# A change to a kernel

A Trainium2 kernel in Tile. Each change is traced through the code before it is run; then its result is given, and at the end why.

## The inputs

From the reference program:

~~~python
D_MODEL = 1024
BATCH = 1
SEQ = 256
DEPTH = 2
F32 = jnp.float32
PLE_DIM = 256
EPS = 1e-6
NEG = -1e30
TINY = 1e-30
SSD_W = D_MODEL
SSD_HEAD_DIM = 64
SSD_H = SSD_W // SSD_HEAD_DIM
SSD_G = 2
SSD_HG = SSD_H // SSD_G
SSD_N = 128
SSD_CONV = 5
SSD_XBC = SSD_W + 2 * SSD_G * SSD_N
SSD_CHUNK = 64
HG_W = D_MODEL
HG_HEAD_DIM = 128
HG_H = HG_W // HG_HEAD_DIM
HG_CHUNK = 16
ML_W = D_MODEL
ML_HEAD_DIM = 128
ML_H = ML_W // ML_HEAD_DIM
ML_CHUNK = 64
N_BRANCH = 3
D_FF = 2816
FFN_CONV = 3
IN_SIZES = (SSD_W, SSD_XBC, 2 * SSD_H,
            HG_W, 2 * HG_W, HG_W, HG_W,
            ML_W, ML_W, ML_W, 2 * ML_H, 2 * ML_H, ML_W,
            N_BRANCH * D_MODEL)
N_IN = sum(IN_SIZES)
DEPTH_2 = 1
MIX_WIDTH = D_MODEL
ATTN_WIDTH = MIX_WIDTH // 2
POOL_WIDTH = MIX_WIDTH - ATTN_WIDTH
N_DIFF_HEADS = 4
DIFF_HEAD_DIM = ATTN_WIDTH // (2 * N_DIFF_HEADS)
DIFF_VALUE_DIM = 2 * DIFF_HEAD_DIM
ROT_DIM = DIFF_HEAD_DIM // 4
ROPE_THETA = 500000.0
Q_BLOCK = 128
TOP_K_IN_GROUP = 2
def setup_inputs(seed=0):
    out = dict(first_inputs(seed))
    for name, value in second_inputs(seed + 1).items():
        if name != "x":
            out[name + "_2"] = value
    return out
def setup_inputs(seed=0):
    import zlib
    import numpy as np
    out = dict(_drawn_inputs(seed))
    spreads = {}
    factors = {'ssd_d': 6.849,
     'ssd_norm_g': 3.826,
     'hg_lb_raw': 5.278,
     'hg_norm_g': 6.539,
     'ml_i_bias': 8.0,
     'ml_norm_g': 7.413,
     'norm_ffn_g': 2.998,
     'ffn_conv_b': 3.005,
     'norm1_g_2': 8.0,
     'lambda_q1_2': 8.0,
     'lambda_k1_2': 8.0,
     'lambda_q2_2': 3.501,
     'lambda_k2_2': 8.0,
     'subln_g_2': 8.0,
     'pool_scale_2': 4.29,
     'norm2_g_2': 6.824,
     'b_router_group_2': 8.0,
     'b_router_expert_2': 8.0,
     'final_g_2': 2.957}
    for name, (base, spread) in spreads.items():
        noise = np.random.default_rng([zlib.crc32(name.encode()), seed]).standard_normal(out[name].shape)
        drawn = base * np.exp(spread * noise) if base else spread * noise
        out[name] = jnp.asarray(drawn.astype(out[name].dtype))
    for name, factor in factors.items():
        out[name] = (out[name] * factor).astype(out[name].dtype)
    return out
~~~

## The kernel

This version passes the check below. Parts that the changes do not touch are left out, as marked.

~~~python
import math
from contextlib import ExitStack
import numpy as np
import concourse.bass as bass
import concourse.tile as tile
from concourse import mybir
from concourse._compat import with_exitstack
F32 = mybir.dt.float32
F32R = mybir.dt.float32r
BF = mybir.dt.bfloat16
U8 = mybir.dt.uint8
AF = mybir.ActivationFunctionType
OP = mybir.AluOpType
D = 1024
S = 256
T = 256
NH = 16
DEPTH = 2
N_FF = 22
UB = 8
# ... lines 21 to 27 stand in the diff
EPS = 1e-6
TINY = 1e-30
BIG = 1e30
VEC_L = [("mix_g", 8), ("conv_w", 60), ("conv_b", 12), ("ssd_d", 8), ("ssd_g", 8), ("hg_g", 8), ("ml_g", 8),
         ("ffn_g", 8), ("fconv_w", 132), ("fconv_b", 44), ("sbias", 1), ("alog", 32)]
VEC_G = [("lb", 32), ("fin_g", 8), ("b_ada", 48), ("n1_g", 8), ("subln", 1), ("pscale", 4), ("n2_g", 8),
         ("out_g", 8), ("b_r", 36), ("lam", 4), ("c", 8)]
N_EXP = 32
CAP = 64
LAMBDA_INIT = 0.8 - 0.6 * math.exp(-0.3 * 0)
def raw_unit(e, u):
    return u in RAW_UNITS and e < N_EXP - 1
def offsets(spec):
    out, at = {}, 0
# ... lines 42 to 45 left out
VO, NV = offsets(VEC_L)
# ... lines 47 to 62 left out
def consts():
# ... lines 64 to 69 left out
    for h in (1, 2, 4, 8, 16, 32, 64):
        lv.append(((r // (2 * h)) == (c // (2 * h))) & ((r // h) != (c // h)))
    return np.ascontiguousarray(cm), np.ascontiguousarray(np.stack(lv, 1).astype(f))
def consts2():
# ... lines 74 to 88 left out
    for w in (2, 4, 8, 16):
        left = w // 2
        n = np.clip(at + w - left, 0, S) - np.clip(at - left, 0, S)
        rc.append(np.broadcast_to(1.0 / n[None, :], (128, S)))
# ... lines 93 to 96 left out
SPLITS = [("z", 1024), ("xbc", 1536), ("dt", 32), ("gq", 1024), ("gf", 2048), ("gi", 1024), ("gg", 1024),
          ("mq", 1024), ("mk", 1024), ("mv", 1024), ("mi", 16), ("mf", 16), ("mo", 1024), ("gate", 3072)]
WO, _ = offsets(SPLITS)
def layer_order():
    o = [("small",) if n == "small" else ("S", n, a * 128, (b - a) * 128) for n, a, b in XZ]
# ... lines 102 to 113 left out
def pack_layer(i, l):
# ... lines 115 to 122 left out
    units, small = [], None
    for e in layer_order():
        if e[0] == "S":
            units.append(_units(_blocks(part(*e[1:]))))
        elif e[0] == "M":
            units.append(_moving(part(*e[1:])))
        elif e[0] == "R":
            units.append(_units(_blocks(rest[e[1]])))
        else:
            s = np.concatenate([part("dt", 0, 32), part("mi", 0, 16), part("mf", 0, 16)], 1)
            small = s.reshape(8, 128, 64).transpose(1, 0, 2).reshape(128, 512)
    return np.concatenate(units, 0), np.ascontiguousarray(small)
R_UNITS = {"brs": 8, "brh": 8, "brm": 8, "wout": 8, "up": 44, "down": 22, "ple": 2, "pleg": 8}
def layout(i):
    f = np.float32
    out = {}
    out["xT"] = np.ascontiguousarray(i["x"][0].T.reshape(8, 128, S).transpose(1, 0, 2))
    out["pT"] = np.ascontiguousarray(i["p"][:, 0].transpose(0, 2, 1).reshape(DEPTH, 2, 128, S).transpose(0, 2, 1, 3))
    vecs = []
    for l in range(DEPTH):
        c = {}
        c["mix_g"] = _cols(i["norm_mix_g"][l])
# ... lines 145 to 157 left out
        vecs.append(np.concatenate([c[n] for n, _ in VEC_L], 1))
# ... lines 159 to 167 left out
    out["vecG"] = np.ascontiguousarray(np.concatenate([g[n] for n, _ in VEC_G], 1))
# ... lines 169 to 186 left out
class Stream:
    def __init__(self, nc, pool, plan, n_raw=5, n_hi=5, n_lo=4, ahead=2):
        self.nc, self.pool, self.plan = nc, pool, plan
        self.n_raw, self.n_hi, self.n_lo, self.ahead = n_raw, n_hi, n_lo, ahead
        self.loaded, self.begun, self.done, self.at = 0, 0, 0, 0
        self.raw, self.hi, self.pair = {}, {}, {}
        self.blk, self.pos = None, UB
        self.ring, self.slot, self.deep = set(), None, 0
    def load(self):
        i = self.loaded
        _, ap, w = self.plan[i]
        if len(self.ring) < self.n_raw:
            t = self.pool.tile([128, UW], F32, name="w_raw", bufs=self.n_raw)
            self.ring.add(i)
        else:
            t = self.slot()
        self.nc.sync.dma_start(t[:, :w], ap)
        self.raw[i] = t
        self.loaded += 1
    def begin(self):
        i = self.begun
        self.begun += 1
        if not self.plan[i][0].startswith("f"):
            w = self.plan[i][2]
            hi = self.hi[i] = self.pool.tile([128, UW], F32R, name="w_hi", bufs=self.n_hi)
            self.nc.scalar.copy(hi[:, :w], self.raw[i][:, :w])
    def end(self):
# ... lines 214 to 218 left out
        if i not in self.hi:
            self.pair[i] = raw
            return
        hi = self.hi.pop(i)
        lo = self.pool.tile([128, UW], F32R, name="w_lo", bufs=self.n_lo)
        self.nc.vector.tensor_sub(lo[:, :w], raw[:, :w], hi[:, :w].bitcast(F32))
        self.pair[i] = (hi, lo)
    def get(self, name, ahead=None):
        i = self.at
        ahead = self.ahead if ahead is None else ahead
# ... lines 229 to 231 left out
        while True:
            while self.loaded < min(n, self.done + self.n_raw + self.deep):
                self.load()
# ... lines 235 to 242 left out
    def fill(self):
        while self.loaded < self.n_raw:
            self.load()
        for _ in range(self.ahead + 1):
            self.begin()
            self.end()
    def block(self, name):
        if self.pos == UB:
            self.blk, self.pos = self.get(name), 0
        hi, lo = self.blk
        sl = slice(self.pos * 128, self.pos * 128 + 128)
        self.pos += 1
        return hi[:, sl], lo[:, sl]
class Multi:
    def __init__(self, net, n, dt=F32):
        self.t = [net.slot(dt) for _ in range((n + 3) // 4)]
    def ch(self, c, n=1):
        o = (c % 4) * T
        return self.t[c // 4][:, o:o + n * T]
class Net:
    def __init__(self, ctx, tc, aps, dbg=None):
        self.tc, self.nc, self.aps, self.dbg = tc, tc.nc, aps, dbg or {}
# ... lines 265 to 272 left out
        for l in range(DEPTH):
            u = 0
            for e in layer_order():
                if e[0] == "small":
                    plan.append((f"small{l}", aps[f"wsm{l}"], 512))
                    continue
                n = R_UNITS[e[1]] if e[0] == "R" else e[3] // 128
                for _ in range(n):
                    plan.append((f"{e[1]}{l}", aps[f"wl{l}"][u], UW))
                    u += 1
        for n, a, b in (("u2", 0, 4), ("v2", 4, 8), ("q2", 8, 16), ("o2", 16, 24)):
            plan += [(n, aps["win2"][u], UW) for u in range(a, b)]
        for e in range(N_EXP + 1):
            if e < N_EXP:
                plan += [(f"e{e}", aps["moe"][e, u], UW) for u in range(8)]
            if e:
                plan += [(f"{'f' if raw_unit(e - 1, u) else 'd'}{e - 1}", aps["moe"][e - 1, u], UW) for u in range(8, 12)]
        self.st = Stream(nc, self.wp, plan)
        self.bgs, self.later, self.par = [], [], []
        self.n_slots = 0
        self.hooks = (2, 6)
        self.st.slot = self.slot
# ... lines 295 to 298 left out
    def tmp(self, name, cols, dt=F32, bufs=2):
        return self.act.tile([128, cols], dt, name=name, bufs=bufs)
    def slot(self, dt=F32):
        self.n_slots += 1
        return self.sp.tile([128, SLOT], dt, name=f"s{self.n_slots}", tag="slot", bufs=N_SLOT)
    def dump(self, name, m):
        name += str(self.l)
        if name in self.dbg:
            if isinstance(m, tuple):
                return
            for c in range(8):
                src = m.ch(c) if isinstance(m, Multi) else m[:, c]
                self.nc.sync.dma_start(self.dbg[name][:, c], src)
    def defer(self, fn):
        self.later.append(fn)
    def chain(self, *fns):
        def run(k):
            fns[k]()
            if k + 1 < len(fns):
                self.defer(lambda: run(k + 1))
        run(0)
    def flush(self, once=False):
        while self.later:
            now, self.later = self.later, []
            for fn in now:
                fn()
            if once:
                break
    def tick(self):
        for g in list(self.bgs):
            try:
                if not next(g):
                    break
            except StopIteration:
                self.bgs.remove(g)
    def sequence(self, gens, n):
        for k in range(n):
            while len(gens) <= k:
                yield True
            yield from gens[k]
    def hook(self):
        self.flush(once=True)
        for g in list(self.par):
            try:
                next(g)
            except StopIteration:
                self.par.remove(g)
        self.tick()
    def drain(self, *gens):
        self.flush()
        while self.bgs and (not gens or any(g in self.bgs or g.gi_frame for g in gens)):
            self.tick()
# ... lines 351 to 353 left out
        t.matmul(out, whi, rlo, start=False, stop=False)
        t.matmul(out, wlo, rhi, start=False, stop=stop)
    def s_proj(self, name, n_oc, rhs, evac, nk=8, first=False, start=0):
        rhi, rlo = rhs
        for oc in range(start, n_oc, 2):
            ps = self.ps()
            if first and oc == 0:
                w = [self.st.get(name, ahead=2) for _ in range(2)]
                for kc in range(nk):
                    for j in range(2):
                        sl = slice(kc * 128, kc * 128 + 128)
                        t = self.nc.tensor
                        o = ps[:, j * T:(j + 1) * T]
                        k = dict(skip_group_check=True)
# ... lines 368 to 373 stand in the diff
                        hi, lo = self.st.block(name)
                        self.mm3(ps[:, j * T:(j + 1) * T], hi, lo, rhi.ch(kc), rlo.ch(kc), kc == 0, kc == nk - 1)
                        if self.st.pos in self.hooks:
                            self.hook()
            self.defer(lambda oc=oc, ps=ps: evac(oc, ps))
    def m_proj(self, name, lhs, evac):
        uhi, ulo = lhs
        ps = [self.ps(), self.ps()]
        for quarter in range(4):
            hi, lo = self.st.get(name)
            for k2 in range(2):
                kc = quarter * 2 + k2
                w = slice(k2 * 512, k2 * 512 + 512)
                for tt in range(2):
                    ts = slice(tt * 128, tt * 128 + 128)
                    t = self.nc.tensor
                    a, b = uhi.ch(kc)[:, ts], ulo.ch(kc)[:, ts]
                    t.matmul(ps[tt], a, hi[:, w], start=kc == 0, stop=False)
                    t.matmul(ps[tt], b, hi[:, w], start=False, stop=False)
                    t.matmul(ps[tt], a, lo[:, w], start=False, stop=kc == 7)
                    if tt == 0:
                        self.hook()
        self.defer(lambda: evac(ps))
    def split(self, src, hi, lo):
        self.nc.scalar.copy(hi, src)
        self.nc.vector.tensor_sub(lo, src, hi.bitcast(F32))
    def split_late(self, src, hi, lo):
        self.chain(lambda: self.nc.scalar.copy(hi, src), lambda: self.nc.vector.tensor_sub(lo, src, hi.bitcast(F32)))
# ... lines 402 to 426 stand in the diff
        lv = self.slot()
        nc.gpsimd.dma_start(lv[:, :896], aps["lvm"].rearrange("p a b -> p (a b)"))
        nc.vector.tensor_copy(self.lvm.rearrange("p a b -> p (a b)"), lv[:, :896])
        self.idb = cp.tile([128, 128], BF, name="idb")
        nc.vector.tensor_copy(self.idb, self.ident)
        self.big = cp.tile([128, 2, 128], BF, name="big")
        nc.vector.tensor_scalar(self.big, self.cm[:, 1:3], BIG, None, op0=OP.mult)
        self.pick = cp.tile([48, 16], F32R, name="pick")
        nc.vector.tensor_add(self.pick, self.ident[:48, 0:16], self.ident[:48, 32:48])
        a0 = self.vg[:, GO["lb"][0]:GO["lb"][0] + 16]
        a1 = self.vg[:, GO["lb"][0] + 16:GO["lb"][0] + 32]
        t = cp.tile([128, 6, 16], F32, name="lbt")
        nc.vector.tensor_max(t[:, 0], a0, a1)
        nc.vector.tensor_sub(t[:, 1], a0, t[:, 0])
# ... lines 441 to 451 left out
        nc.vector.tensor_scalar(self.lb1, self.lb, -1.0, 1.0, op0=OP.mult, op1=OP.add)
    def load_vec(self, l):
        self.vl[l] = self.cp.tile([128, NV], F32, name="vl", bufs=2)
        self.nc.scalar.dma_start(self.vl[l], self.aps["vecL"][l])
    def vec(self, name, k=0, n=1):
        o = VO[name][0] + k
        return self.vl[self.l][:, o:o + n]
    def sum_sq(self, ps, sq, first, last):
        def mm():
            for tt in range(2):
                self.nc.tensor.matmul(ps[:, tt:tt + 1], sq[:, tt * 128:tt * 128 + 128], self.one[:, 0:1],
                                      start=first and tt == 0, stop=last, skip_group_check=True)
        return lambda: self.nc.vector.tensor_add(sq[:, :T], sq[:, :T], sq[:, T:]), mm
    def rstd(self, r, ps, width):
        self.nc.scalar.activation(r, ps, AF.Sqrt, scale=1.0 / width, bias=self.eps)
        self.nc.vector.reciprocal(r, r)
    def wide(self, out, r):
        for tt in range(2):
            self.nc.tensor.matmul(out[:, tt * 128:tt * 128 + 128], r[:, tt:tt + 1].to_broadcast([128, 128]), self.ident,
                                  start=True, stop=True)
    def rms_start(self):
        self.hsum = self.bg()
    def rms_add(self, c, r=True):
        sq = self.tmp("sq", 2 * T)
        self.nc.scalar.activation(sq, self.h2c(c), AF.Square)
        ps = self.hsum[:, :2]
        def end():
            self.hr = self.bg()
            self.wide(self.hr, rt)
        if c == 6 and r:
            rt = self.tmp("rt", 4)[:, :2]
            self.defer(lambda: self.chain(*self.sum_sq(ps, sq, False, True), lambda: self.rstd(rt, ps, D), end))
        else:
# ... lines 485 to 493 stand in the diff
        late = []
        for c in range(8):
            u = self.tmp("u_f", T)
            nc.vector.scalar_tensor_tensor(u, self.h[:, c], g[:, c:c + 1], r, op0=OP.mult, op1=OP.mult)
            if late:
# ... lines 499 to 506 stand in the diff
                self.nc.scalar.copy(dst(oc), ps)
            else:
                self.nc.scalar.mul(dst(oc), ps, scale)
        return ev
# ... lines 511 to 533 stand in the diff
        for p in range(4):
            f, qg = self.slot(), self.slot()
            f3 = f[:, :1024].rearrange("p (d c) -> p d c", d=2)
            self.s_proj(f"gf{l}", 2, u, self.raw_to(lambda oc, f3=f3: f3[:, 1]))
            self.s_proj(f"gf{l}", 2, u, self.raw_to(lambda oc, f3=f3: f3[:, 0]))
            self.s_proj(f"gq{l}", 2, u, self.raw_to(lambda oc, qg=qg: qg[:, 0:512]))
            self.s_proj(f"gg{l}", 2, u, self.raw_to(lambda oc, qg=qg: qg[:, 512:1024]))
            if p % 2 == 0:
                v = self.slot()
                def ev(ps, v=v):
                    for tt in range(2):
                        nc.scalar.copy(v[:, tt * 512:tt * 512 + 512], ps[tt])
                self.m_proj(f"gi{l}", u, ev)
            self.flush()
            hgs.append(self.hgrn(p, f, qg, v, yh))
            if p == 0:
                hg = self.sequence(hgs, 7)
                self.bgs.append(hg)
        def gate():
            g = Multi(self, 8)
            self.s_proj(f"gate{l}", 8, u, self.raw_to(lambda c: g.ch(c, 2)))
            return g
        def branch(n, b, g, yy):
            self.flush()
            for k in range(2):
                nc.scalar.activation(g.t[k][:, :1024], g.t[k][:, :1024], AF.Sigmoid)
            def ev(oc, ps):
# ... lines 561 to 563 left out
                else:
                    t = self.tmp("x2b", 2 * T)
                    nc.vector.tensor_mul(t, ps, g.ch(oc, 2))
                    nc.vector.tensor_add(m, m, t)
                if n == 2:
                    self.defer(lambda: self.split_late(m, mm[0].ch(oc, 2), mm[1].ch(oc, 2)))
            self.s_proj(f"br{b}{l}", 8, yy, ev)
        def ml(hf):
            q, k, v, mo = (self.slot() for _ in range(4))
            self.s_proj(f"mq{l}", 4, u, self.raw_to(lambda c: q[:, c * T:c * T + 2 * T]))
            self.s_proj(f"mk{l}", 4, u, self.raw_to(lambda c: k[:, c * T:c * T + 2 * T], 128 ** -0.5))
            def ev(ps, v=v):
                for tt in range(2):
                    w = v[:, tt * 516:tt * 516 + 516].rearrange("p (a b) -> p a b", a=4)
                    nc.scalar.copy(w[:, :, 0:128], ps[tt].rearrange("p (a b) -> p a b", a=4))
                    nc.vector.memset(w[:, :, 128:129], 1.0)
            self.m_proj(f"mv{l}", u, ev)
            self.s_proj(f"mo{l}", 4, u, self.raw_to(lambda c: mo[:, c * T:c * T + 2 * T]))
            self.flush()
            hgs.append(self.mlstm(hf, q, k, v, mo, ym))
        g = gate()
        self.drain(ssd)
        yy = ys.pop()
        self.dump("y_ssd", yy)
        self.mg = Multi(self, 8)
        branch(0, "s", g, yy)
        ym = (Multi(self, 8, F32R), Multi(self, 8, F32R))
        hgs.append(self.ml_pre())
        self.hooks = H[1]
        ml(0)
        ml(1)
        self.hooks = H[2]
        g = gate()
        self.drain(*hgs[:4])
# ... lines 598 to 600 left out
        self.drain(hg)
        self.hooks = (2, 6)
        self.dump("y_ml", ym)
        mm = (Multi(self, 8, F32R), Multi(self, 8, F32R))
        branch(2, "m", g, ym)
        pp = (Multi(self, 2, F32R), Multi(self, 2, F32R))
        pt = self.slot()
        nc.scalar.dma_start(pt[:, :512].rearrange("p (a b) -> p a b", a=2), self.aps["pT"][l])
# ... lines 609 to 611 left out
        self.bgs.append(ada)
        def evo(oc, ps):
            self.add_h(oc, ps)
            self.defer(lambda: self.rms_add(oc))
        self.flush()
        self.s_proj(f"wout{l}", 8, mm, evo, first=True)
        ple = Multi(self, 8)
        self.bgs.remove(ada)
        self.hooks = (1, 3, 5, 7)
        self.s_proj(f"ple{l}", 8, pp, self.raw_to(lambda c: ple.ch(c, 2)), nk=2)
        self.hooks = (2, 6)
        self.flush()
        self.dump("hmix", self.h)
        u = self.norm(self.vec("ffn_g", 0, 8), self.h_rstd())
        fhi, flo = Multi(self, N_FF, F32R), Multi(self, N_FF, F32R)
        def conv3(oc, ps):
            i = oc // 2
            t = self.tmp("x2a", 2 * T, bufs=3)
            xs, ys = ([a[:, j * T:(j + 1) * T] for j in range(2)] for a in (ps, t))
            w = lambda j, k: self.vec("fconv_w", k * 2 * N_FF + j * N_FF + i)
            def mid():
                for j in range(2):
                    nc.scalar.activation(ys[j], xs[j], AF.Identity, scale=w(j, 1), bias=self.vec("fconv_b", j * N_FF + i))
            def sides():
                for j in range(2):
                    for k in (0, 2):
                        o = k - 1
                        a, b = max(0, -o), T - max(0, o)
                        nc.vector.scalar_tensor_tensor(ys[j][:, a:b], xs[j][:, a + o:b + o], w(j, k), ys[j][:, a:b],
                                                       op0=OP.mult, op1=OP.add)
            def act():
                nc.scalar.activation(ys[0], ys[0], AF.Silu)
            def gate():
                nc.vector.tensor_mul(ys[0], ys[0], ys[1])
            def parts():
                self.split_late(ys[0], fhi.ch(i), flo.ch(i))
            self.chain(mid, sides, act, gate, parts)
        self.s_proj(f"up{l}", 2 * N_FF, u, conv3, first=True)
        self.bgs.append(ada)
        self.flush()
        hh = (Multi(self, 8, F32R), Multi(self, 8, F32R))
        def evd(oc, ps):
            self.add_h(oc, ps)
            self.defer(lambda: self.split_late(self.h2c(oc), hh[0].ch(oc, 2), hh[1].ch(oc, 2)))
        self.s_proj(f"down{l}", 8, (fhi, flo), evd, nk=N_FF)
        self.flush()
# ... lines 658 to 664 stand in the diff
            t = self.tmp("x2b", 2 * T)
# ... lines 666 to 675 stand in the diff
        sq = self.tmp("sq", 2 * T)
        for j in range(2):
            self.nc.scalar.activation(sq[:, j * T:(j + 1) * T], self.h[:, c + j], AF.Square, scale=self.gv("fin_g", c + j))
        ps = self.hsum2[:, :2]
        self.defer(lambda: self.chain(*self.sum_sq(ps, sq, c == 0, c == 6)))
    def h_rstd(self):
        self.flush()
        return self.hr[:, :T]
    def add_h(self, oc, ps):
        self.nc.vector.tensor_add(self.h2c(oc), self.h2c(oc), ps)
    def conv5(self, oc, ps):
        nc = self.nc
        w = lambda c, k: self.vec("conv_w", k * 12 + c)
        def mid():
            for j in range(2):
                nc.scalar.activation(self.xbc.ch(oc + j), ps[:, j * T:(j + 1) * T], AF.Identity, scale=w(oc + j, 2),
                                     bias=self.vec("conv_b", oc + j))
        def sides():
            for j in range(2):
                x, y = ps[:, j * T:(j + 1) * T], self.xbc.ch(oc + j)
                for k in (0, 1, 3, 4):
                    o = k - 2
                    a, b = max(0, -o), T - max(0, o)
                    nc.vector.scalar_tensor_tensor(y[:, a:b], x[:, a + o:b + o], w(oc + j, k), y[:, a:b],
# ... lines 700 to 705 stand in the diff
        hi, lo = self.st.get(f"small{l}")
        ps = self.ps()
        for kc in range(8):
            w = slice(kc * 64, kc * 64 + 64)
            self.mm3(ps[:64, :T], hi[:, w], lo[:, w], u[0].ch(kc), u[1].ch(kc), kc == 0, kc == 7)
        self.bgs.append(self.small_post(ps))
    def small_post(self, ps):
        nc = self.nc
        sm = self.tmp("u_f", T)
        nc.scalar.activation(sm[:64], ps[:64, :T], AF.Identity, bias=self.vec("sbias")[:64])
        yield
        pt = self.bg()
        for tt in range(2):
            nc.tensor.transpose(pt[:, tt * 64:tt * 64 + 64], sm[:64, tt * 128:tt * 128 + 128], self.ident[:64, :64])
# ... lines 720 to 722 left out
        wb = self.slot()
        ab, e, z, z2, p, lp = (wb[:, k * 128:k * 128 + 128].rearrange("p (a b) -> p a b", a=2) for k in range(6))
        nc.vector.scalar_tensor_tensor(ab, raw, -1.0, raw, op0=OP.mult, op1=OP.max)
        nc.scalar.activation(e, ab, AF.Exp, scale=-1.0)
        a = self.tmp("a_exp", 32, bufs=1)
        nc.scalar.activation(a, self.vec("alog", 0, 32), AF.Exp)
        nc.vector.tensor_scalar(z, e, 2.0, None, op0=OP.add)
# ... lines 730 to 733 left out
        for k in (15, 13, 11, 9, 7, 5, 3):
            nc.vector.scalar_tensor_tensor(p, p, 1.0 / k, z2, op0=OP.add, op1=OP.mult)
        nc.vector.scalar_tensor_tensor(lp, p, 1.0, z, op0=OP.add, op1=OP.mult)
        nc.vector.tensor_scalar(lp, lp, 2.0, None, op0=OP.mult)
        self.dt = self.act.tile([128, 2, 32], F32, name="dt")
        nc.vector.scalar_tensor_tensor(self.dt, raw[:, :, 0:32], 0.0, lp[:, :, 0:32], op0=OP.max, op1=OP.add)
        self.lf = self.act.tile([128, 2, 16], F32, name="lf")
        nc.vector.scalar_tensor_tensor(self.lf, raw[:, :, 48:64], 0.0, lp[:, :, 48:64], op0=OP.min, op1=OP.subtract)
# ... lines 742 to 750 left out
    def ssd(self, z, ys):
        nc = self.nc
        xbc, la, dt = self.xbc, self.la, self.dt
        cbs = self.slot()
        cb = [cbs[:, g * 512:g * 512 + 512].rearrange("p (a b) -> p a b", a=2) for g in range(2)]
        def cb_mm(g):
            ps = self.bg()
            for j in range(2):
                nc.tensor.matmul(ps[:, j * T:j * T + T], xbc.ch(8 + g)[:, j * 128:j * 128 + 128], xbc.ch(10 + g),
                                 start=True, stop=True)
            return ps
        def cb_out(g, ps):
            nc.scalar.copy(cbs[:, g * 512:g * 512 + 512], ps)
        xt = [self.slot(), self.slot()]
        def xt_mm(c4, tt):
            ps = self.bg()
            for c in range(4):
                nc.tensor.transpose(ps[:, c * 128:c * 128 + 128], xbc.ch(c4 * 4 + c)[:, tt * 128:tt * 128 + 128],
# ... lines 769 to 771 left out
        for c4 in range(2):
            for tt in range(2):
                if pend:
                    nc.scalar.copy(pend[0], pend[1])
                pend = (xt[tt][:, c4 * 512:c4 * 512 + 512], xt_mm(c4, tt))
                yield
        nc.scalar.copy(pend[0], pend[1])
        ps = cb_mm(0)
        yield
        cb_out(0, ps)
        ps = cb_mm(1)
# ... lines 783 to 785 left out
        ps, pb = self.bg(), self.bg()
# ... lines 787 to 799 left out
        def exponents(h):
            PO[h] = []
            for d in range(2):
                p = self.bg()
                self.spread(p, row, 48, h, d)
                PO[h].append(p)
        def exps(h):
            po = PO.pop(h)
            e = self.tmp("x3", 768).rearrange("p (a b) -> p a b", a=2)
            for d in range(2):
                k = 16 * d + h
                nc.scalar.activation(e[:, d, :256], po[d][:, :256], AF.Exp, scale=-1.0, bias=nb[:, d, k:k + 1])
                nc.scalar.activation(e[:, d, 256:], po[d][:, 256:384], AF.Exp, scale=-1.0, bias=nb[:, 1 - d, k:k + 1])
            E[h] = e
        def weights(h):
            g, e = h // 8, E.pop(h)
            at = self.tmp("x2b", 512).rearrange("p (a b) -> p a b", a=2)
            ab = self.tmp("u_f", 256).rearrange("p (a b) -> p a b", a=2)
            st = nc.vector.scalar_tensor_tensor
            for j in range(2):
                dg = slice(j * 128, j * 128 + 128)
                near, far = (dt[:, j, 16 * d + h:16 * d + h + 1] for d in (j, 1 - j))
                st(at[:, j], e[:, j, :256], near, cb[g][:, j], op0=OP.mult, op1=OP.mult)
                st(ab[:, j], e[:, 1 - j, 256:], far, cb[g][:, j, dg], op0=OP.mult, op1=OP.mult)
# ... lines 824 to 833 left out
        def gated(c):
            py = PY.pop(c)
            y = xbc.ch(c)
            nc.vector.scalar_tensor_tensor(y, y, self.vec("ssd_d", c), py[:, :T], op0=OP.mult, op1=OP.add)
# ... lines 838 to 850 left out
        out = Multi(self, 8, F32R), Multi(self, 8, F32R)
        ys.append(out)
        ps = self.bg()
        for c in range(0, 8, 2):
            sq = self.tmp("sq", 2 * T)
            nc.scalar.activation(sq, xbc.ch(c, 2), AF.Square)
            yield True
            add, mm = self.sum_sq(ps[:, (c // 4) * 2:(c // 4) * 2 + 2], sq, c == 0, c % 4 == 2)
            add()
# ... lines 860 to 868 left out
        for g in range(2):
            r = pr[:, g * T:g * T + T]
            yield True
            for c in range(4 * g, 4 * g + 4):
                y = xbc.ch(c)
                nc.vector.scalar_tensor_tensor(y, y, self.vec("ssd_g", c), r, op0=OP.mult, op1=OP.mult)
                if c % 2:
                    x, hi, lo = xbc.ch(c - 1, 2), out[0].ch(c - 1, 2), out[1].ch(c - 1, 2)
                    nc.scalar.copy(hi, x)
                    yield True
                    nc.vector.tensor_sub(lo, x, hi.bitcast(F32))
        yield
    def rows(self, src, k):
        nc = self.nc
        row = self.slot(F32R)[:k, :768].rearrange("p (a b) -> p a b", a=2)
        nc.scalar.copy(row[:, :, :T], src[:k])
# ... lines 885 to 889 left out
    def spread(self, p, row, k, h, d):
        t = self.nc.tensor
        t.matmul(p[:, :384], self.pick[:k, h:h + 1].to_broadcast([k, 128]), row[:, d], start=True, stop=True)
        t.matmul(p[:, d * 128:d * 128 + 128], self.idb, self.big[:, d], start=False, stop=True, skip_group_check=True)
        t.matmul(p[:, 256:384], self.idb, self.big[:, d], start=False, stop=True, skip_group_check=True)
    def hgrn(self, p, f, qg, v, out):
# ... lines 896 to 898 left out
        kk = self.slot()
        k4 = kk[:, :1024].rearrange("p (d c t) -> p d c t", d=2, c=2)
        for d in range(2):
            nc.scalar.activation(kk[:, d * 512:d * 512 + 512], f[:, (1 - d) * 512:(1 - d) * 512 + 512], AF.Sigmoid,
                                 scale=-1.0)
            yield
        nc.scalar.activation(f[:, :1024], f[:, :1024], AF.Sigmoid)
        yield
        nc.scalar.activation(qg[:, :1024], qg[:, :1024], AF.Silu)
        yield
        for d in range(2):
            for c in range(2):
                k = d * 8 + p * 2 + c
                b, b1 = self.lb[:, l, k:k + 1], self.lb1[:, l, k:k + 1]
                nc.vector.tensor_scalar(f4[:, 1 - d, c], f4[:, 1 - d, c], b1, b, op0=OP.mult, op1=OP.add)
# ... lines 914 to 916 left out
        qq = self.slot()
        kcs, att = self.slot(), qg
        nc.vector.tensor_add(kcs[:, 0:512], kk[:, 0:512], kk[:, 512:1024])
        yield
        nc.vector.tensor_mul(qq[:, :1024].rearrange("p (d c) -> p d c", d=2), q[:, None, :].to_broadcast([128, 2, 512]),
# ... lines 922 to 933 left out
        kc = kcs[:, 512:1024]
        nc.scalar.copy(kc.rearrange("p (n a h) -> p n a h", a=2, h=1), ap(ka, 0, [[2, T], [513, 2], [1, 1]]))
# ... lines 936 to 940 left out
        while h < 128:
# ... lines 942 to 944 left out
            mul = nc.vector.tensor_mul
            pos = [[512 + h, 2], [2 * h, n], [1, h]]
            x = ap(ka, 0, pos)
            mul(x, x, ap(fa, 512 + h, [[-(512 + h), 2], [2 * h, n], [0, h]]))
            h2 = 2 * h
            if h < 64:
                kc = kcs[:, 512 * (lev % 2):512 * (lev % 2) + 512]
                nc.scalar.copy(kc.rearrange("p (n a h) -> p n a h", a=2, h=h2),
                               ap(ka, 0, [[2 * h2, n // 2], [512 + h2, 2], [1, h2]]))
            x = ap(qa, 0, pos)
            mul(x, x, ap(fa, h, [[512 - h, 2], [2 * h, n], [0, h]]))
            if h < 64:
                x = ap(fa, 0, [[2 * h, 2 * n], [1, 1]])
                mul(x, x, ap(fa, h, [[2 * h, 2 * n], [1, 1]]))
            if lev == 0:
                nc.vector.tensor_mul(a3, pd, self.ident[:, None, :].to_broadcast([128, 4, 128]))
            nc.vector.copy_predicated(a3, self.lvm[:, lev][:, None, :].to_broadcast([128, 4, 128]), ps)
# ... lines 962 to 965 left out
        ps = self.bg()
# ... lines 967 to 972 left out
        nc.scalar.copy(off, ps)
# ... lines 974 to 989 left out
        rs = self.tmp("g_rs", 4)
        nc.scalar.activation(rs, ss, AF.Sqrt, scale=1.0 / 128, bias=self.eps)
        nc.vector.reciprocal(rs, rs)
        on = kcs[:, 0:512]
        for k in range(4):
            nc.vector.tensor_scalar(on[:, k * 128:k * 128 + 128], po[:, k * 128:k * 128 + 128], rs[:, k:k + 1], None,
# ... lines 996 to 1000 left out
    def finish(self, on, g, gate, out, k0):
        nc = self.nc
        ps = self.bg()
# ... lines 1004 to 1008 left out
        for c in range(2):
            nc.vector.scalar_tensor_tensor(y[:, c * T:c * T + T], ps[:, c * T:c * T + T], self.vec(g, k0 + c), gate(c),
                                           op0=OP.mult, op1=OP.mult)
        nc.scalar.copy(out[0].ch(k0, 2), y)
        yield
        nc.vector.tensor_sub(out[1].ch(k0, 2), y, out[0].ch(k0, 2).bitcast(F32))
    def ml_pre(self):
        nc, lf, ig = self.nc, self.lf, self.ig
        ps = self.bg()
# ... lines 1018 to 1036 left out
        ps = self.bg()
# ... lines 1038 to 1041 left out
        w = self.slot()
# ... lines 1043 to 1050 left out
        ps = self.bg()
# ... lines 1052 to 1058 left out
        nc.scalar.activation(en, en, AF.Exp, scale=-1.0)
        self.ml_en = en
        yield
    def mlstm(self, hf, q, k, v, mo, out):
        nc = self.nc
        st = self.slot()
        st4 = st[:, :1024].rearrange("p (t c n) -> p t c n", t=2, c=4)
        mv = self.tmp("ml_mv", 16).rearrange("p (a b c) -> p a b c", a=2, b=4)
        P, W, N = {}, {}, {}
        nc.scalar.activation(mo[:, :1024], mo[:, :1024], AF.Sigmoid)
        yield
        def scores(c):
# ... lines 1071 to 1076 left out
            for d in range(2):
                p = self.bg()
                self.spread(p, self.ml_m, 40, h, d)
                pm.append(p)
            P[c] = pq, pm
        def weights(c):
# ... lines 1083 to 1086 left out
            for d in range(2):
# ... lines 1088 to 1091 left out
                nc.scalar.activation(e[:, :256], pm[d][:, :256], AF.Exp, scale=-1.0, bias=self.ml_a[:, d, hc:hc + 1])
                nc.scalar.activation(e[:, 256:384], pm[d][:, 256:384], AF.Exp, scale=-1.0,
# ... lines 1094 to 1096 left out
                sc.append(w)
            W[c] = sc
        def values(c):
# ... lines 1100 to 1102 left out
            for tt in range(2):
# ... lines 1104 to 1111 left out
                pn.append(p)
            N[c] = pn
        def heads(c):
# ... lines 1115 to 1124 left out
            for tt in range(2):
                y = st4[:, tt, c]
                nc.vector.tensor_scalar(y, pn[tt][:, 0:128], den[:, tt, 0:1], None, op0=OP.mult)
                nc.vector.scalar_tensor_tensor(y, pn[tt][:, 129:257], den[:, tt, 1:2], y, op0=OP.mult, op1=OP.add)
# ... lines 1129 to 1142 left out
        rs = self.tmp("ml_rs", 8).rearrange("p (a b) -> p a b", a=2)
        nc.scalar.activation(rs, mv[:, :, :, 1], AF.Sqrt, bias=self.eps)
        yield
        nc.vector.reciprocal(rs, rs)
        def norm(c2):
            for c in range(2 * c2, 2 * c2 + 2):
                for tt in range(2):
                    nc.vector.tensor_scalar(st4[:, tt, c], st4[:, tt, c], mv[:, tt, c, 0:1], rs[:, tt, c:c + 1],
                                            op0=OP.subtract, op1=OP.mult)
        norm(0)
        yield
        yield True
        norm(1)
# ... lines 1156 to 1162 left out
    def ada(self, g0, g1):
        nc, cp = self.nc, self.cp
        if g0 == 0:
            self.sc = cp.tile([128, 8], F32, name="ada_c")
            nc.scalar.activation(self.sc, self.gv("c", 0, 8), AF.Silu)
            self.mod = cp.tile([128, 48], F32, name="ada_mod")
        sc, mod = self.sc, self.mod
        def load(k):
            w = self.slot()[:, :UW]
            nc.scalar.dma_start(w, self.aps["wada"][k])
            return w
        nxt = load(g0 * 8)
        for g in range(g0, g1):
            acc = self.slot()[:, :UW]
            for kc in range(8):
                w = nxt
                if g * 8 + kc < g1 * 8 - 1:
                    nxt = load(g * 8 + kc + 1)
                if kc == 0:
                    nc.vector.tensor_scalar(acc, w, sc[:, 0:1], None, op0=OP.mult)
                else:
                    nc.vector.scalar_tensor_tensor(acc, w, sc[:, kc:kc + 1], acc, op0=OP.mult, op1=OP.add)
# ... lines 1185 to 1193 left out
    def before2(self):
        nc, cp = self.nc, self.cp
        cmt, rct, wpt = self.slot(), self.slot(), self.slot()
        nc.scalar.dma_start(cmt[:, :640], self.aps["cm2"][:, 0:640])
        nc.scalar.dma_start(rct[:, :1024], self.aps["cm2"][:, 640:1664])
        nc.scalar.dma_start(wpt[:, :512], self.aps["wp2"].rearrange("p a b -> p (a b)"))
# ... lines 1200 to 1202 left out
        nc.scalar.dma_start(iot, self.aps["cm2"][:, 1664:1856])
        self.io64, self.earlier = iot[:, 0:128], iot[:, 128:192].rearrange("p (a b) -> p a b", a=8)
        self.wr = cp.tile([128, 8, 36], F32, name="wr2")
        nc.scalar.dma_start(self.wr, self.aps["wr2"])
        yield
        self.gs1 = cp.tile([128, 8], F32, name="gs1")
        nc.vector.scalar_tensor_tensor(self.gs1, self.mod[:, 8:16], 1.0, self.gv("n1_g", 0, 8), op0=OP.add, op1=OP.mult)
# ... lines 1210 to 1217 left out
        ps = self.bg()
# ... lines 1219 to 1223 left out
        nc.vector.tensor_scalar(nlam, nlam, LAMBDA_INIT, None, op0=OP.subtract)
        yield
    def before_moe(self):
        nc, wr = self.nc, self.wr
        gs = self.gs2 = self.cp.tile([128, 8], F32, name="gs2")
        nc.vector.scalar_tensor_tensor(gs, self.mod[:, 32:40], 1.0, self.gv("n2_g", 0, 8), op0=OP.add, op1=OP.mult)
# ... lines 1230 to 1232 left out
        ps = self.bg()
        for kc in range(8):
            nc.tensor.matmul(ps[:, :36], self.mod[:, 24 + kc:25 + kc].to_broadcast([128, 128]), wr[:, kc],
# ... lines 1236 to 1239 left out
        nc.vector.tensor_mul(wr, wr, gs[:, :, None].to_broadcast([128, 8, 36]))
        self.shb = self.slot()
        for c4 in range(2):
            ps = self.bg()
            for c in range(4):
                k = 24 + c4 * 4 + c
                nc.tensor.matmul(ps[:, c * 128:c * 128 + 128], self.mod[:, k:k + 1].to_broadcast([128, 128]), self.ident,
                                 start=True, stop=True)
            yield
            nc.scalar.copy(self.shb[:, c4 * 512:c4 * 512 + 512], ps)
            yield
    def shifted(self, u, k, hi, lo):
        b = self.mod[:, k:k + 1]
        self.nc.scalar.activation(hi, u, AF.Identity, bias=b)
        self.nc.vector.scalar_tensor_tensor(lo, u, b, hi.bitcast(F32), op0=OP.add, op1=OP.subtract)
    def block2(self):
        nc = self.nc
        self.l = 0
        self.flush()
# ... lines 1259 to 1265 left out
        ps = self.bg()
# ... lines 1267 to 1269 left out
        u = Multi(self, 8, F32R), Multi(self, 8, F32R)
# ... lines 1271 to 1274 left out
        up = [self.slot(), self.slot()]
# ... lines 1276 to 1278 left out
        def evu(oc, ps):
            nc.scalar.copy(up3[oc // 2][:, :, 8:8 + T], ps.rearrange("p (a b) -> p a b", a=2))
        self.s_proj("u2", 4, u, evu, first=True)
        self.flush()
# ... lines 1283 to 1288 left out
        self.bgs.append(first_out())
        v = self.slot()
        def ev(ps):
            for tt in range(2):
                nc.scalar.copy(v[:, tt * 512:tt * 512 + 512], ps[tt])
# ... lines 1294 to 1300 left out
        st = self.slot()
# ... lines 1302 to 1306 left out
        self.st.deep = DEEP
        hg, sqs = Multi(self, 8), []
# ... lines 1309 to 1344 left out
    def attention(self, hd, qk, v, at, mm):
# ... lines 1346 to 1348 left out
        ps = self.bg()
        nc.tensor.matmul(ps, self.pm, x, start=True, stop=True)
        yield
        two = lambda a: a.rearrange("p (a b) -> p a b", a=2)
# ... lines 1353 to 1385 left out
        ps = self.bg()
# ... lines 1387 to 1392 left out
        ps = self.bg()
# ... lines 1394 to 1398 left out
        st, ss, rs = at["st"], at["ss"], at["rs"]
# ... lines 1400 to 1425 left out
    def pool(self, up, mm):
# ... lines 1427 to 1434 left out
        for g, w in enumerate((2, 4, 8, 16)):
            x = up(g)
            a, lo, hi = x, 0, n
            width, k = 1, 0
            buf = self.slot()
            while width < w:
# ... lines 1441 to 1446 left out
                else:
                    lo, hi = lo + d, hi - d
# ... lines 1449 to 1475 left out
    def moe(self, sqs, hg):
# ... lines 1477 to 1514 left out
        two = act.tile([128, 2, 8], F32, name="r_two")
# ... lines 1516 to 1519 left out
        ps = self.bg()
# ... lines 1521 to 1608 left out
        def gu_unit(e, k, u):
# ... lines 1610 to 1613 left out
            hi, lo = self.st.get(f"e{e}", ahead=2)
# ... lines 1615 to 1641 left out
        def d_unit(e, n, u):
# ... lines 1643 to 1647 left out
            parts = self.st.get(f"{'f' if raw else 'd'}{e}", ahead=2)
            for k2 in range(2):
                kc = u * 2 + k2
                w = slice(k2 * 512, k2 * 512 + 512)
                first, last = kc == 0, kc == 3
# ... lines 1653 to 1677 left out
        first = prep(0)
# ... lines 1679 to 1724 left out
        self.drain()
        hg, ps = Multi(self, 8), self.ps()
# ... lines 1727 to 1732 left out
    def overflow(self, xhi, xlo, after):
# ... lines 1734 to 1744 left out
        st = s2[:, :2 * T].rearrange("p (a b) -> p a b", a=2)
        t = nc.tensor
        with tc.If(cnt > CAP):
            with tc.For_i(0, N_EXP) as e:
                def load(k, w):
                    for u in range(4):
                        src = self.aps["moe"][bass.ds(e, 1), 4 * k + u].rearrange("o p c -> p (o c)")
                        nc.sync.dma_start(w[u][:, :UW], src)
# ... lines 1753 to 1801 left out
    def end_sums(self, hg, ps, accs=None):
# ... lines 1803 to 1834 left out
def kernel_body(ctx: ExitStack, tc: tile.TileContext, aps, out, dbg=None):
# ... lines 1836 to 1841 left out
    b.drain()
    b.block2()
def kernel(**inputs):
# ... lines 1845 to 1847 left out
    arrays, aps = {}, {}
    for name, a in layout({k: np.asarray(v) for k, v in inputs.items()}).items():
        arrays[f"in_{name}"] = a
        aps[name] = nc.dram_tensor(f"in_{name}", a.shape, mybir.dt.from_np(a.dtype), kind="ExternalInput").ap()
# ... lines 1852 to 1856 left out
~~~

## The check

Each version is built for the chip and then run in the instruction-level simulator with its race detector on. The run must end, and the outputs must be finite and agree with the reference within bounds. A version can fail by a data race, a semaphore race, a deadlock, NaN or inf, wrong values, a read of memory that it has not written, or a refusal by the build. The simulator fills memory that was never written with NaN and refuses most reads of bytes that still belong to an earlier tile. Tile gives a tile its slot at its first write; tiles of one tag take their slots in the order in which the code first writes them, while other ready work may be reordered; a deadlock over slots is found when the kernel is built.

## Change 1, to the kernel above

~~~diff
--- before.py
+++ after.py
@@ -21,7 +21,7 @@
 SLOT = 1032
 N_SLOT = 26
 DEEP, DEEP2 = 13, 8
-XZ = ("xbc", 0, 4), ("z", 0, 2), ("xbc", 4, 8), ("z", 2, 4), ("xbc", 8, 12), ("z", 4, 6), ("small", 0, 0), ("z", 6, 8)
+XZ = ("z", 0, 4), ("xbc", 0, 8), ("z", 4, 6), ("xbc", 8, 12), ("small", 0, 0), ("z", 6, 8)
 RAW_UNITS = (11,)
 H = (2, 6), (2, 5, 7), (2, 5, 7)
 UW = UB * 128
@@ -368,6 +368,8 @@
                         t.matmul(o, w[j][0][:, sl], rhi.ch(kc), start=kc == 0 and j == 0, stop=False, **k)
                         t.matmul(o, w[j][0][:, sl], rlo.ch(kc), start=False, stop=False, **k)
                         t.matmul(o, w[j][1][:, sl], rhi.ch(kc), start=False, stop=kc == nk - 1, **k)
+                    if first > 1 and kc % 2:
+                        self.hook()
             else:
                 for j in range(2):
                     for kc in range(nk):
@@ -402,25 +404,31 @@
     def setup(self):
         nc, aps, cp = self.nc, self.aps, self.cp
         self.h = self.act.tile([128, 8, T], F32, name="h")
+        self.vl = {}
+        self.load_vec(0)
         for c in range(0, 8, 2):
-            (nc.sync if c < 4 else nc.scalar).dma_start(self.h[:, c:c + 2], aps["xT"][:, c:c + 2])
+            (nc.sync if c == 4 else nc.scalar).dma_start(self.h[:, c:c + 2], aps["xT"][:, c:c + 2])
+            if c == 0:
+                self.st.load()
+                self.st.load()
         self.eps = cp.tile([128, 1], F32, name="eps")
         nc.vector.memset(self.eps, EPS)
         self.one = cp.tile([128, 128], F32, name="one")
         nc.vector.memset(self.one, 1.0)
         self.rms_start()
+        self.raw_start()
+        for c in range(0, 8, 2):
+            self.raw_add(0, c)
+            if c == 0:
+                self.st.fill()
         for c in range(0, 8, 2):
             self.rms_add(c)
-        self.vl = {}
-        self.load_vec(0)
         self.cm = cp.tile([128, 6, 128], F32, name="cm")
         nc.gpsimd.dma_start(self.cm, aps["cm"].rearrange("p (a b) -> p a b", a=6))
         self.ident, self.ls, self.lg, self.up_, self.dn_, self.ones = (self.cm[:, k] for k in range(6))
         self.vg = cp.tile([128, NG], F32, name="vg")
         nc.gpsimd.dma_start(self.vg, aps["vecG"])
-        self.flush()
-        self.st.fill()
-        self.first = self.h_rstd()
+        self.flush(once=True)
     def setup2(self):
         nc, aps, cp = self.nc, self.aps, self.cp
         self.lvm = cp.tile([128, 7, 128], U8, name="lvm")
@@ -485,9 +493,24 @@
             self.defer(lambda: self.chain(*self.sum_sq(ps, sq, c == 0, c == 6)))
     def h2c(self, c):
         return self.h[:, c:c + 2].rearrange("p a b -> p (a b)")
-    def norm(self, g, r):
+    def raw_start(self):
+        self.hg = Multi(self, 8, F32R), Multi(self, 8, F32R)
+    def raw_add(self, l, c):
+        o = VO["mix_g"][0]
+        for k in (c, c + 1):
+            g, hi = self.vl[l][:, o + k:o + k + 1], self.hg[0].ch(k)
+            self.nc.scalar.mul(hi, self.h[:, k], g)
+            self.nc.vector.scalar_tensor_tensor(self.hg[1].ch(k), self.h[:, k], g, hi.bitcast(F32),
+                                                op0=OP.mult, op1=OP.subtract)
+    def norm(self, g, r, u=None):
+        if u is None:
+            u = Multi(self, 8, F32R), Multi(self, 8, F32R)
+        for _ in self.norm_steps(g, r, u):
+            pass
+        return u
+    def norm_steps(self, g, r, u):
         nc = self.nc
-        hi, lo = Multi(self, 8, F32R), Multi(self, 8, F32R)
+        hi, lo = u
         def lower():
             lo_, u_, hi_ = late.pop(0)
             nc.vector.tensor_sub(lo_, u_, hi_.bitcast(F32))
@@ -499,8 +522,9 @@
                 lower()
             nc.scalar.copy(hi.ch(c), u)
             late.append((lo.ch(c), u, hi.ch(c)))
+            yield
         lower()
-        return hi, lo
+        yield
     def raw_to(self, dst, scale=None):
         def ev(oc, ps):
             if scale is None:
@@ -511,23 +535,41 @@
     def layer(self, l):
         nc = self.nc
         self.l = l
-        u = self.norm(self.vec("mix_g", 0, 8), self.h_rstd() if l else self.first)
+        u = Multi(self, 8, F32R), Multi(self, 8, F32R)
+        rs = self.slot()[:, :T]
+        self.xbc = Multi(self, 12)
+        z = Multi(self, 8)
+        def evz(oc, ps):
+            if oc < n_raw:
+                t = self.tmp("x2b", 2 * T)
+                two = lambda x: x.rearrange("p (a b) -> p a b", a=2)
+                def scale():
+                    nc.vector.tensor_mul(two(t), two(ps), rs[:, None, :].to_broadcast([128, 2, T]))
+                self.chain(scale, lambda: nc.scalar.activation(z.ch(oc, 2), t, AF.Silu))
+            else:
+                nc.scalar.activation(z.ch(oc, 2), ps, AF.Silu)
+        ys = []
+        ssd = self.scan = self.ssd(z, ys)
+        n_raw = XZ[0][2]
+        self.s_proj(f"z{l}", 2, self.hg, evz, first=2)
+        self.h_rstd()
+        nc.scalar.copy(rs, self.hr[:, :T])
+        norm = self.norm_steps(self.vec("mix_g", 0, 8), rs, u)
+        self.par.append(norm)
+        self.hooks = (1, 3, 5, 7)
+        self.s_proj(f"z{l}", n_raw, self.hg, evz, start=2)
+        self.hooks = (2, 6)
+        for _ in norm:
+            pass
         if l == 0:
             self.setup2()
         if l + 1 < DEPTH:
             self.load_vec(l + 1)
-        self.xbc = Multi(self, 12)
-        z = Multi(self, 8)
-        def evz(oc, ps):
-            nc.scalar.activation(z.ch(oc, 2), ps, AF.Silu)
-        ys = []
-        ssd = self.ssd(z, ys)
-        for n, a, b in XZ:
+        for n, a, b in XZ[1:]:
             if n == "small":
                 self.small(l, u)
-                self.bgs.append(ssd)
             else:
-                self.s_proj(f"{n}{l}", b, u, self.conv5 if n == "xbc" else evz, first=n == "xbc" and a == 0, start=a)
+                self.s_proj(f"{n}{l}", b, u, self.conv5 if n == "xbc" else evz, start=a)
         yh, ym = (Multi(self, 8, F32R), Multi(self, 8, F32R)), None
         hgs = []
         self.hooks = H[0]
@@ -658,7 +700,9 @@
         self.dump("hffn", self.h)
         self.rms_start()
         last = l == DEPTH - 1
-        if last:
+        if not last:
+            self.raw_start()
+        else:
             self.hsum2 = self.bg()
             self.bgs.insert(0, self.before2())
         def evg(oc, ps):
@@ -666,10 +710,21 @@
             def add():
                 nc.vector.tensor_mul(t, t, ple.ch(oc, 2))
                 nc.vector.tensor_add(self.h2c(oc), self.h2c(oc), t)
-            self.chain(lambda: nc.scalar.activation(t, ps, AF.Sigmoid), add,
-                       lambda: self.last_add(oc) if last else self.rms_add(oc))
+            def parts():
+                if last:
+                    self.last_add(oc)
+                else:
+                    self.raw_add(l + 1, oc)
+                    self.rms_add(oc)
+            self.chain(lambda: nc.scalar.activation(t, ps, AF.Sigmoid), add, parts)
         self.s_proj(f"pleg{l}", 8, hh, evg, first=True)
-        self.drain()
+        if last:
+            self.drain()
+        else:
+            while self.bgs:
+                self.tick()
+            for _ in range(3):
+                self.flush(once=True)
         self.dump("h_end", self.h)
     def last_add(self, c):
         self.rms_add(c, False)
@@ -700,6 +755,8 @@
                                                    op0=OP.mult, op1=OP.add)
         def act():
             nc.scalar.activation(self.xbc.ch(oc, 2), self.xbc.ch(oc, 2), AF.Silu)
+            if oc == 10:
+                self.bgs.append(self.scan)
         self.chain(mid, sides, act)
     def small(self, l, u):
         nc = self.nc
~~~

### Trace

1. The hunks in diff order.
- `XZ`: weight order becomes z 0-4, xbc 0-8, z 4-6, xbc 8-12, small, z 6-8. `layer_order` reads it for both packing and plan.
- `s_proj`: with `first > 1`, a hook runs after each odd `kc`.
- `setup`: `load_vec(0)` moves up, two weight loads go early, the h DMAs change queues, `raw_start`/`raw_add` are added, `fill` moves up, and the final flush is limited to one round.
- `raw_start`, `raw_add`: `self.hg`, two Multis in F32R (4 slots of tag "slot"), hold h*g as hi and lo.
- `norm` is split into `norm_steps`, a generator.
- `layer`: new slot `rs`, new `evz` that scales PSUM by `rs`, `ssd` kept as `self.scan`, and the first z projections run on `self.hg`.
- End of layer: `raw_add(l + 1, oc)`, and a shorter drain.
- `conv5`: `act` for oc 10 appends `self.scan` to `bgs`.

2. Order of the stream. The plan gives `z` 0-4 four units (512/128). `s_proj(f"z{l}", 2, ..., first=2)` makes one trip, oc=0, and takes two units by `get`. `s_proj(f"z{l}", n_raw, ..., start=2)` makes one trip, oc=2, and takes 16 blocks, which is two units. Then `XZ[1:]` takes xbc 8 units, z 2, xbc 4, small, z 2. Totals are z 8 and xbc 12, matching 1024 and 1536 columns. `pos` returns to 8 after each unit, so no unit is split. Order closes.

3. Setup. Is `vl[0]` written before `raw_add` reads it? `load_vec(0)` issues its DMA before the loop over h, and each `h[:, c:c+2]` has its DMA above `raw_add(0, c)`. `self.eps` and `self.one` are still set by memset before the deferred rms work. The two early `self.st.load()` calls put tiles in the ring, and `fill` continues from `self.loaded` = 2 up to 5. These are tracked tiles, so the reads wait for the DMAs.

4. `raw_add` operands. `scalar.mul(hi, h[:, k], g)` has a [128,1] scale in SBUF; the Trainium skill's ScalarE page allows a per-partition pointer scale. `scalar_tensor_tensor` computes h*g - hi into F32R, with operands in SBUF, the same form as `shifted`. hg is first written in `raw_add` and read by the first z matmul, so every chunk 0..7 has a writer (c = 0, 2, 4, 6 and c+1).

5. State of `later` at the end of `setup`. `rms_add` for c=0,2,4 defers its sum chain, and c=6 defers `add, mm, rstd, end`. `flush(once=True)` runs the first `add` of each and leaves the `mm` steps. During the first z projection, hooks fall at kc = 1, 3, 5, 7: the first runs `mm`, the second `rstd`, the third `end`, which sets `self.hr` and writes it through `wide`. The fourth finds nothing more of this chain. So `self.hr` exists before the projection finishes.

6. The first z evacuation. At the end of its single trip `s_proj` executes `self.defer(lambda oc=oc, ps=ps: evac(oc, ps))`, so `later` holds `evz(0, ps)`. The next statements in `layer` are, in order:
`self.h_rstd()`
`nc.scalar.copy(rs, self.hr[:, :T])`
Question: does anything run `evz(0, ps)` before the copy? `h_rstd` begins with `self.flush()`, with `once` false, and `flush` loops `while self.later`, calling every fn. So `evz(0, ps)` runs inside `h_rstd`.

7. Following that call. oc = 0 and `n_raw = XZ[0][2]` = 4, so the first branch is taken. `self.chain(scale, ...)` calls `run(0)`, which calls `fns[0]()` at once, so this is emitted:
`nc.vector.tensor_mul(two(t), two(ps), rs[:, None, :].to_broadcast([128, 2, T]))`
Then the Silu is deferred, and the same `while` loop emits it on its next round, writing `z.ch(0, 2)`.

8. Who writes `rs` before that multiply? `rs = self.slot()[:, :T]` is a fresh tile at the top of `layer`, with no write there. The only printed write is the `scalar.copy` after `h_rstd()` returns. The hooks, the rms chain and `evz` write other tiles, `rt`, `hr`, `t` and `z` among them. So the multiply precedes the only write in program order. Dependencies follow the order of the code, so the later copy is ordered behind this read, not ahead of it. The multiply for oc 0 reads 256 columns of a tile without contents: its slot is given only at the first write, and the bytes are unwritten or another tile's.

9. Could oc=2 be affected too? Its evac is deferred after the copy has been emitted, so its `scale` reads a written `rs`. Only chunks 0 and 1 of z meet the fault. In layer 1, the same two statements stand in the same order with a new `rs`, so it repeats there.

10. Remaining places. `norm_steps` reads `rs` after the copy, and `par.append(norm)` followed by `for _ in norm` finishes the generator; a `next` on the spent generator later only raises StopIteration, which `hook` catches. `u` is complete before the xbc projection reads it.

11. `self.scan`: `small` has no printed hook, and it appends `small_post` before oc 10's third chain step. That step comes in a hook of z 6-8, so `ssd` follows `small_post` in `bgs`. `small_post`'s plain yields break the tick, so `self.dt` and `self.la` are taken only after it ends. All xbc Silu instructions stand before the scan's reads. That closes.

12. End of layer 0. `evg` at oc=6 leaves sigmoid, add, parts for three `flush(once=True)` rounds; parts runs `raw_add(1, 6)` and defers the sum chain, whose remaining steps then fall to the next layer's hooks or to the flush in `h_rstd`. `vl[1]` was loaded during layer 0. Nothing unwritten there.

13. Weighing. The order in steps 6 to 8 is fixed by Python control flow and holds on every schedule; no other suspicion stayed open. The forecast is that the first z scaling reads `rs` before any write, a read of memory that was never written or still belongs to another tile. NaN in z would only be its consequence, and a complaint from the builder about the unplaced tile is the less likely face of the same fault.

Verdict before the run: it reads memory that it has not written, or goes out of bounds (chance of passing: 4 in 100).

### Result

The version read memory that it had not written, or went out of bounds.

~~~text
RuntimeError: Attempt to read data for sbuf tensor s9_147 (id: 36) accessed memory that's uninitialized
~~~

## Trying a fix

Steps 6 to 8 found it. In s9_147 the 9 is the ninth slot: four for self.hg, four for u, then rs; 147 and id 36 are the tool's own. The repair must write rs before evz(0, ps) is emitted.

~~~diff
--- before.py
+++ after.py
@@ -553,6 +553,6 @@
         n_raw = XZ[0][2]
         self.s_proj(f"z{l}", 2, self.hg, evz, first=2)
+        nc.scalar.copy(rs, self.hr[:, :T])
         self.h_rstd()
-        nc.scalar.copy(rs, self.hr[:, :T])
         norm = self.norm_steps(self.vec("mix_g", 0, 8), rs, u)
         self.par.append(norm)
~~~

The copy now precedes the flush, so both raw evacuations read a written rs. The risk is self.hr: in layer 0 its end step falls at the third hook, in layer 1 at the fourth and last, after add, mm and rstd, so the current factor exists both times, with no hook to spare in layer 1. Slot or PSUM pressure behind left-out lines may still hide a second fault, but the printed counts close. Chance of passing: 82 in 100.

The patched version passed the check.

The pass confirms that moving the copy ahead of the flush in `h_rstd` is enough; the patched version was not run on a chip. The swap cures the fault, adds no needless order and keeps the whole change. It gives up a guarantee: the copy no longer follows a flush that completes `self.hr`, so it rests on the hook count, which leaves layer 1 none to spare. No other printed place needs mending.

## Why change 1 failed

Dependencies follow program order, so a write emitted after a read cannot serve it. The rule comes from the code's order and the message.

Before the change `evz` read only `ps` and wrote `z`, so a flush could run it at any point. The norm took its factor from `h_rstd` after the flush had completed `self.hr`, and no deferred evacuation used it.

On a chip z chunks 0 and 1 would be scaled by whatever bytes the slot held, a real harm by the code, not run.

The trace in hindsight. The forecast was right, and by the real cause. Steps 6 to 8 decided it, and they hold. The message settles step 13's remaining doubt: the build let the read through and the simulator reported it as uninitialized memory. Step 11 passed over left-out lines of `small_post`, and the pass of the patched version does not contradict it. Step 9's repeat in layer 1 was not seen by itself, because the failing run stopped first; the patched version mends both layers with the same two lines.

To carry over. When a deferred evacuation starts to read a tile written later in the same function, check which flush or hook can run it first, the flush in `h_rstd` here, and whether the write is emitted before the evacuation's read.
